# A change to a kernel

A Trainium2 kernel in Tile for eight cores. Each change is traced through the code before it is run; then its result is given, and at the end why.

## The inputs

From the reference program:

~~~python
D_MODEL = 1024
BATCH = 1
SEQ = 1024
DEPTH = 1
N_META = 16
CHUNK = 128
HGRN_HEADS = 4
HGRN_HEAD_DIM = 128
HGRN_WIDTH = HGRN_HEADS * HGRN_HEAD_DIM
CONV_GROUPS = 4
CONV_WIDTH_CH = 512
CONV_K = 3
MIX_WIDTH = HGRN_WIDTH + CONV_WIDTH_CH
IN_PROJ_WIDTH = 4 * HGRN_WIDTH + 3 * CONV_WIDTH_CH
N_EXPERTS = 64
TOP_K = 8
EXPERT_FF = 256
SHARED_FF = 256
ROUTED_SCALE = 2.5
EXPERT_BLOCK = 128
EPS = 1e-6
kernel_name = 'hymba_hgrn2_shortconv_moe'
_drawn_inputs = setup_float32
def setup_float32(seed: int = 0) -> dict:
    key = jax.random.key(0)
    ks = jax.random.split(key, 20)
    nrm = jax.random.normal
    return {
        'x': nrm(ks[0], (BATCH, SEQ, D_MODEL), jnp.float32),
        'meta_tokens': nrm(ks[1], (N_META, D_MODEL), jnp.float32),
        'norm_mix_g': 1.0 + 0.02 * nrm(ks[2], (DEPTH, D_MODEL), jnp.float32),
        'w_in': nrm(ks[3], (DEPTH, D_MODEL, IN_PROJ_WIDTH), jnp.float32) * D_MODEL ** -0.5,
        'lb_table': 0.5 * nrm(ks[4], (DEPTH + 1, HGRN_WIDTH), jnp.float32),
        'hgrn_norm_g': 1.0 + 0.02 * nrm(ks[5], (DEPTH, HGRN_WIDTH), jnp.float32),
        'conv_w': nrm(ks[6], (DEPTH, CONV_K, CONV_WIDTH_CH), jnp.float32) * CONV_K ** -0.5,
        'conv_norm_g': 1.0 + 0.02 * nrm(ks[7], (DEPTH, CONV_WIDTH_CH), jnp.float32),
        'w_out': nrm(ks[8], (DEPTH, MIX_WIDTH, D_MODEL), jnp.float32) * MIX_WIDTH ** -0.5,
        'norm_ffn_g': 1.0 + 0.02 * nrm(ks[9], (DEPTH, D_MODEL), jnp.float32),
        'w_router': nrm(ks[10], (DEPTH, D_MODEL, N_EXPERTS), jnp.float32) * D_MODEL ** -0.5,
        'router_bias': 0.01 * nrm(ks[11], (DEPTH, N_EXPERTS), jnp.float32),
        'w_gate_e': nrm(ks[12], (DEPTH, N_EXPERTS, D_MODEL, EXPERT_FF), jnp.float32) * D_MODEL ** -0.5,
        'w_up_e': nrm(ks[13], (DEPTH, N_EXPERTS, D_MODEL, EXPERT_FF), jnp.float32) * D_MODEL ** -0.5,
        'w_down_e': nrm(ks[14], (DEPTH, N_EXPERTS, EXPERT_FF, D_MODEL), jnp.float32) * EXPERT_FF ** -0.5,
        'w_gate_s': nrm(ks[15], (DEPTH, D_MODEL, SHARED_FF), jnp.float32) * D_MODEL ** -0.5,
        'w_up_s': nrm(ks[16], (DEPTH, D_MODEL, SHARED_FF), jnp.float32) * D_MODEL ** -0.5,
        'w_down_s': nrm(ks[17], (DEPTH, SHARED_FF, D_MODEL), jnp.float32) * SHARED_FF ** -0.5,
        'norm_final_g': 1.0 + 0.02 * nrm(ks[18], (D_MODEL,), jnp.float32),
    }
def setup_float32(seed=0):
    import zlib
    import numpy as np
    out = dict(_drawn_inputs(seed))
    spreads = {}
    factors = {}
    for name, (base, spread) in spreads.items():
        noise = np.random.default_rng([zlib.crc32(name.encode()), seed]).standard_normal(out[name].shape)
        drawn = base * np.exp(spread * noise) if base else spread * noise
        out[name] = __import__('jax').numpy.asarray(drawn.astype(out[name].dtype))
    for name, factor in factors.items():
        out[name] = (out[name] * factor).astype(out[name].dtype)
    return out
def setup_inputs():
    return {k: jnp.asarray(v).astype(jnp.bfloat16) for k, v in setup_float32(0).items()}
~~~

## The kernel

This version passes the check below. Parts that the changes do not touch are left out, as marked.

~~~python
import numpy as np
import concourse.bass as bass
from concourse.libnrt import PhysicalAddress, get_dma_mask_from_physical, logical_to_physical_core_id
from concourse import mybir
from concourse.kernels.custom_comms.mesh import (
    tile_mesh_allgather_device,
    tile_mesh_alltoall_device,
    tile_mesh_reducescatter_device,
)
F32 = mybir.dt.float32
F16 = mybir.dt.float16
BF16 = mybir.dt.bfloat16
U8 = mybir.dt.uint8
U16 = mybir.dt.uint16
U32 = mybir.dt.uint32
I32 = mybir.dt.int32
ACT = mybir.ActivationFunctionType
ALU = mybir.AluOpType
PSUM = bass.MemoryType.PSUM
GROUPS = [list(range(8))]
ALLAX = ("core_a", "core_b", "hbm")
HEADAX = ("core_b", "hbm")
EPS = 1e-6
H = 16
NT = 512
T = H + NT
TOK = 1024
CAP = 192
NCH = CAP // 16
NP = 2
TP = 128 // NP
CP = 1024 // NP
BLK = ((0, 128), (128, CAP - 128))
def input_shard_spec():
    return {
        "w_gate_e": (None, ALLAX, None, None),
        "w_up_e": (None, ALLAX, None, None),
        "w_down_e": (None, ALLAX, None, None),
        "lb_table": (None, HEADAX),
        "hgrn_norm_g": (None, HEADAX),
        "conv_norm_g": (None, HEADAX),
        "conv_w": (None, None, HEADAX),
    }
def _pack(parts, dt):
    off, n, cols = {}, 0, []
    for k, a in parts:
        a = a.reshape(128, -1).astype(dt)
        off[k] = (n, n + a.shape[1])
        n += a.shape[1]
        cols.append(a)
    return np.ascontiguousarray(np.concatenate(cols, 1)), off
def _consts16():
    p = np.arange(128)
    return _pack(
        [
            ("tri", p[:, None] < p[None, :]),
            ("ones", np.ones((128, 128))),
            ("r16", p[:, None] // 8 == p[None, :] % 16),
            ("emask", p[:, None] % 8 == np.arange(8)[None, :]),
            ("tok8", np.repeat(8 * (np.arange(8)[None, :] * 128 + p[:, None] + 1), 8, 1)),
            ("iota16", np.tile(np.repeat(np.arange(16), 8), (128, 8))),
            ("zsel", (np.arange(240)[None, :] == 112 + p[:, None] % 16)),
            ("iotac", np.tile(np.repeat(np.arange(NCH) - 256, 64), (128, 1))),
        ],
        np.float16,
    )
def _consts32():
    p = np.arange(128)
    c = np.arange(NCH)
    return _pack(
        [
            ("psum2", (p[:, None] % TP == p[None, :] % TP)),
            ("cmask", (c[None, :] % 8) == p[:, None] // 16),
            ("dump", np.stack([1025 + p, 1025 + 128 + p % 64], 1)),
        ],
        np.float32,
    )
def kernel(tc, ins, outs):
# ... lines 79 to 93 left out
    part_d = nc.dram_tensor("part_rows", [TOK + CAP, 1024], BF16)
    rows_d = nc.dram_tensor("xn_rows", [TOK, 1024], F16)
    halo_d = nc.dram_tensor("halo_rows", [32, 1024], BF16)
# ... lines 97 to 104 left out
    def after(ins, *deps):
        for d in deps:
            tc.add_manual_dep(
                ins.ins,
                d.ins.name,
                mybir.DependencyInfo(mybir.DependencyClass.Sync, mybir.DependencyReason.DATA),
                reason="pacing",
            )
        return ins
    with ExitStack() as st:
        P = st.enter_context(tc.tile_pool(name="const", bufs=1))
        W = st.enter_context(tc.tile_pool(name="wts", bufs=1))
        MX = ExitStack()
        M = MX.enter_context(tc.tile_pool(name="mix", bufs=1))
        MS = MX.enter_context(tc.tile_pool(name="mixs", bufs=2))
        LD = ExitStack()
# ... lines 121 to 125 left out
        ident = P.tile([128, 128], F16, name="ident")
# ... lines 127 to 129 left out
        for i in range(4):
            t = M.tile([128, 1024], BF16, name=f"xt{i}")
            nc.sync.dma_start(out=t[:], in_=x[bass.ds(s_half * 512 + i * 128, 128), :])
            xt.append(t)
        win = M.tile([128, 8, 7, 128], BF16, name="win")
        win_d = ins["w_in"][0].rearrange("(k p) (g h c) -> p k g h c", p=128, g=7, h=4)
        def load_win(g):
            nc.sync.dma_start(
                out=win[:, :, g, :],
                in_=win_d[:, :, g, bass.ds(s_head, 1), :].rearrange("p k o c -> p k (o c)"),
            )
        load_win(1)
        xh = M.tile([16, 1024], BF16, name="xh")
        nc.sync.dma_start(out=xh[:], in_=halo_d[bass.ds(s_half * 16, 16), :])
        halfm = P.tile([128, 1], F32, name="halfm")
        nc.sync.dma_start(out=halfm[:], in_=half_d[bass.ds(sp, 1)].rearrange("o p c -> (o p) c"))
        vecs = P.tile([32, 128], BF16, name="vecs")
# ... lines 147 to 154 left out
        mask = P.tile([128, 128], U8, name="mask")
        nc.sync.dma_start(out=mask[:], in_=mask_d[:, :])
        xown = P.tile([128, 1024], BF16, name="xown")
        nc.sync.dma_start(out=xown[:], in_=x[bass.ds(sp * 128, 128), :])
        wout = M.tile([128, 8, 1024], BF16, name="wout")
        nc.sync.dma_start(out=wout[:], in_=ins["w_out"][0].rearrange("(k p) n -> p k n", p=128))
        wr = W.tile([128, 8, 64], BF16, name="wr")
        nc.sync.dma_start(out=wr[:], in_=ins["w_router"][0].rearrange("(k p) n -> p k n", p=128))
        gffn = P.tile([128, 1024], BF16, name="gffn")
        nc.sync.dma_start(out=gffn[:], in_=ins["norm_ffn_g"][0:1, :].to_broadcast([128, 1024]))
        rbias = P.tile([128, 64], BF16, name="rbias")
        nc.sync.dma_start(out=rbias[:], in_=ins["router_bias"][0:1, :].to_broadcast([128, 64]))
        k16 = P.tile([128, c16.shape[1]], F16, name="k16")
        nc.sync.dma_start(out=k16[:], in_=c16_d[:, :])
        k32 = P.tile([128, c32.shape[1]], F32, name="k32")
        nc.sync.dma_start(out=k32[:], in_=c32_d[:, :])
        LD.close()
        wgs = W.tile([128, 8, 256], BF16, name="wgs")
        wus = W.tile([128, 8, 256], BF16, name="wus")
        wds = W.tile([128, 2, 1024], BF16, name="wds")
        gfin = P.tile([128, CP], BF16, name="gfin")
        def load_shared(*deps):
            for t, n in ((wgs, "w_gate_s"), (wus, "w_up_s"), (wds, "w_down_s")):
                after(nc.sync.dma_start(out=t[:], in_=ins[n][0].rearrange("(k p) n -> p k n", p=128)), *deps)
        def load_gfin(*deps):
            for c in range(NP):
                after(
                    nc.sync.dma_start(
                        out=gfin[c * TP : (c + 1) * TP, :],
                        in_=ins["norm_final_g"][c * CP : (c + 1) * CP]
                        .rearrange("(o n) -> o n", o=1)
                        .to_broadcast([TP, CP]),
                    ),
                    *deps,
                )
        def zero_rows(p0, p1, *deps):
            zb = z16[:].bitcast(BF16)
            for lo, hi in ((0, TOK // 2), (TOK // 2, TOK), (TOK, TOK + 128))[p0:p1]:
                after(
                    nc.sync.dma_start(
                        out=part_d[lo:hi, :].rearrange("(p r) (h c) -> p (r h) c", p=128, h=2),
                        in_=zb.unsqueeze(1).to_broadcast([128, (hi - lo) // 64, 512]),
                    ),
                    *deps,
                )
            if p1 < 4:
                return
            after(
                nc.sync.dma_start(
                    out=part_d[TOK + 128 :, :].rearrange("p (h c) -> p h c", h=2),
                    in_=zb[0 : CAP - 128].unsqueeze(1).to_broadcast([CAP - 128, 2, 512]),
                ),
                *deps,
            )
        wge, wue, wde = {}, {}, {}
        def load_expert(pool, e, parts, *deps):
            for dst, nm, n in ((wge, "wge", "w_gate_e"), (wue, "wue", "w_up_e"), (wde, "wde", "w_down_e")):
                if nm[1] not in parts:
                    continue
                t = pool.tile([128, 2, 1024] if nm == "wde" else [128, 8, 256], BF16, name=f"{nm}{e}")
                d = nc.sync.dma_start(out=t[:], in_=ins[n][0, e].rearrange("(k p) n -> p k n", p=128))
                after(d, *deps)
                dst[e] = t
        def C16(k):
            return k16[:, o16[k][0] : o16[k][1]]
        def C32(k):
            return k32[:, o32[k][0] : o32[k][1]]
        onesb = P.tile([128, 128], BF16, name="onesb")
        nc.gpsimd.memset(onesb[:], 1.0)
        one1 = P.tile([128, 1], F32, name="one1")
        nc.gpsimd.memset(one1[:], 1.0)
        epst = P.tile([128, 1], F32, name="epst")
        nc.gpsimd.memset(epst[:], EPS)
        z16 = P.tile([128, 512], F16, name="z16")
        nc.gpsimd.memset(z16[:], 0.0)
        h1 = P.tile([128, 1024], F32, name="h1")
        xT2 = P.tile([128, 8, 128], F16, name="xT2")
        xrow = P.tile([128, 1024], F16, name="xrow")
        gates = P.tile([128, 64], F16, name="gates")
        vT = P.tile([128, 32], F32, name="vT")
        gR = P.tile([128, 8, 8], F16, name="gR")
        def rstd_of(ss, n, dst):
            nc.scalar.activation(dst, ss, ACT.Ln, scale=1.0 / n, bias=epst[0 : dst.shape[0], :])
            nc.scalar.activation(dst, dst, ACT.Exp, scale=-0.5)
        with MX:
            xT = M.tile([128, 8, T], F16, name="xT")
            with tc.tile_pool(name="psM", bufs=1, space=PSUM) as ps, tc.manual_schedule(
                engines={mybir.EngineType.PE, mybir.EngineType.Activation, mybir.EngineType.DVE}
            ):
                SPL = ((0, 256), (256, T))
                def warm(n):
                    wps = ps.tile([128, 512], F32, name="b6")
                    for _ in range(n):
                        nc.tensor.matmul(wps[:], lhsT=z16[:, 0:128], rhs=z16[:], start=True, stop=True)
                warm(14)
                hm1 = M.tile([128, 1], F32, name="hm1")
                identb = M.tile([32, 32], BF16, name="identb")
                nc.vector.tensor_copy(identb[:], ident[0:32, 0:32])
                xns = {}
                def norm(i):
                    src = xh if i == 0 else xt[i - 1]
                    n = 16 if i == 0 else 128
                    ss = MS.tile([128, 1], F32, name="ss", bufs=4)
                    sq = MS.tile([128, 1024], BF16, name="sq", bufs=1)
                    nc.scalar.activation(sq[0:n, :], src[0:n, :], ACT.Square, accum_out=ss[0:n, :])
                    rs = MS.tile([128, 1], F32, name="rs", bufs=4)
                    rstd_of(ss[0:n, :], 1024, rs[0:n, :])
                    xns[i] = (src, n, rs)
                def scale(i):
                    src, n, rs = xns[i]
                    xn = MS.tile([128, 1024], F16, name="xn", bufs=3)
                    nc.vector.tensor_scalar_mul(xn[0:n, :], src[0:n, :], rs[0:n, :])
                    xns[i] = (xn, n)
                def trans(i, bank):
                    xn, n = xns[i]
                    pt = ps.tile([128, 8, 128], F16, name=bank)
                    for k in range(8):
                        nc.tensor.transpose(pt[:, k, 0:n], xn[0:n, k * 128 : (k + 1) * 128], ident[0:n, 0:n])
                    xns[i] = (pt, n)
                def evac(i):
                    pt, n = xns[i]
                    c0 = NT if i == 0 else (i - 1) * 128
                    nc.vector.tensor_tensor(
                        xT[:, :, c0 : c0 + n],
                        pt[:, :, 0:n],
                        vT[:, 0:8].unsqueeze(2).to_broadcast([128, 8, n]),
                        op=ALU.mult,
                    )
                pjt = {}
                def proj_half(g, j):
                    if j == 0:
                        pjt[g] = ps.tile([128, 2, 512], F32, name="pp", bufs=2)
                    a0, a1 = SPL[j]
                    for k in range(8):
                        nc.tensor.matmul(
                            pjt[g][:, j, 0 : a1 - a0],
                            lhsT=win[:, k, g, :],
                            rhs=xT[:, k, a0:a1],
                            start=(k == 0),
                            stop=(k == 7),
                        )
# ... lines 296 to 299 left out
                pv = ps.tile([128, 32], BF16, name="b5")
# ... lines 301 to 320 left out
                lb = M.tile([128, 4], F32, name="lb")
# ... lines 322 to 329 left out
                def proj(g):
                    proj_half(g, 0)
                    proj_half(g, 1)
                    return pjt[g]
                def tokens(t, g, fn):
                    for j, (a0, a1) in enumerate(((0, 256), (256, NT))):
                        fn(t[:, a0:a1], pjt[g][:, j, 0:256])
                ez = M.tile([128, T], F32, name="ez")
                lf = M.tile([128, T], F32, name="lf")
                kk = M.tile([128, T], F32, name="kk")
                b = M.tile([128, 1 + NT], F32, name="b")
                bh = M.tile([128, H], F32, name="bh")
                nc.gpsimd.memset(b[:, 0:1], 0.0)
                def decays(j):
                    a0, a1 = SPL[j]
                    nc.scalar.activation(ez[:, a0:a1], pjt[1][:, j, 0 : a1 - a0], ACT.Exp, scale=-1.0)
                    nc.scalar.activation(ez[:, a0:a1], ez[:, a0:a1], ACT.Ln, bias=one1[:])
                    nc.scalar.activation(ez[:, a0:a1], ez[:, a0:a1], ACT.Exp, scale=-1.0)
                    nc.scalar.activation(lf[:, a0:a1], ez[:, a0:a1], ACT.Ln, scale=omlb, bias=lbf)
                def keys(j):
                    a0, a1 = SPL[j]
                    nc.vector.tensor_tensor_scan(
                        b[:, 1 + a0 : 1 + min(a1, NT)],
                        one1[:, 0:1].to_broadcast([128, min(a1, NT) - a0]),
                        lf[:, a0 : min(a1, NT)],
                        0.0 if j == 0 else b[:, a0 : a0 + 1],
                        op0=ALU.mult,
                        op1=ALU.add,
                    )
                    nc.vector.tensor_scalar(kk[:, a0:a1], ez[:, a0:a1], nomlb, omlb, op0=ALU.mult, op1=ALU.add)
# ... lines 360 to 364 left out
                pvt = ps.tile([128, 4, 128], F32, name="b5")
# ... lines 366 to 374 left out
                pvh = ps.tile([16, 128], F32, name="b6")
# ... lines 376 to 388 left out
                q = M.tile([128, NT], F32, name="q")
                tokens(q, 0, lambda o, i_: nc.scalar.copy(o, i_))
                qx = q[:]
                vv = M.tile([128, 4, 128], F16, name="vv")
                nc.scalar.copy(vv[:], pvt[:])
                vh = M.tile([16, 128], F16, name="vh")
                nc.scalar.copy(vh[:], pvh[:])
                proj(5)
                ed = M.tile([128, T], F32, name="ed")
# ... lines 398 to 405 left out
                LV = (64, 32, 16)
                lev = {}
                for L in LV:
# ... lines 409 to 411 left out
                    ek = M.tile([128, nb, L], F32, name=f"ek{L}")
                    eq = M.tile([128, nb, L], F32, name=f"eq{L}")
                    nc.gpsimd.tensor_tensor(eq[:], bv[:, :, 1, :], ref, op=ALU.subtract)
                    lev[L] = (ek, eq, nb, bv, ref)
                def lev_sub(L):
                    ek, eq, nb, bv, ref = lev[L]
                    nc.vector.tensor_tensor(ek[:], ref, bv[:, :, 0, :], op=ALU.subtract)
                def lev_exp(L):
                    ek, eq, nb, bv, ref = lev[L]
                    nc.scalar.activation(ek[:], ek[:], ACT.Exp)
                    nc.scalar.activation(eq[:], eq[:], ACT.Exp)
                def lev_mul(L):
                    ek, eq, nb, bv, ref = lev[L]
                    kv = kx.rearrange("p (n a l) -> p n a l", a=2, l=L)
                    qv = qx.rearrange("p (n a l) -> p n a l", a=2, l=L)
                    kt_ = M.tile([128, nb, L], F16, name=f"kt{L}")
                    qt_ = M.tile([128, nb, L], F16, name=f"qt{L}")
                    g_k = nc.vector.tensor_mul(kt_[:], ek[:], kv[:, :, 0, :])
                    nc.gpsimd.tensor_mul(qt_[:], eq[:], qv[:, :, 1, :])
                    if L == 16:
                        zero_rows(0, 4, g_k)
                        load_expert(W, 0, "gu", g_k)
                    return kt_, qt_
                dcc = M.tile([128, 2, 4], F32, name="dcc")
# ... lines 436 to 438 left out
                kh = M.tile([128, T], F16, name="kh")
                nc.vector.tensor_mul(kh[:], ed[:], kk[:])
                nc.scalar.activation(dcc[:], dcc[:], ACT.Exp)
                pkt = ps.tile([128, 5, 128], F16, name="b6")
# ... lines 443 to 447 left out
                khT = M.tile([128, 5, 128], F16, name="khT")
                nc.vector.tensor_copy(khT[:, 0:4, :], pkt[:, 0:4, :])
                nc.vector.tensor_copy(khT[0:16, 4, :], pkt[0:16, 4, :])
                u = M.tile([128, 2 + NT], F32, name="u")
# ... lines 452 to 457 left out
                ekd = M.tile([128, 32, 16], F32, name="ekd")
                eqd = M.tile([128, 32, 16], F32, name="eqd")
                nc.vector.tensor_tensor(ekd[:], ref, bv, op=ALU.subtract)
                pdS = ps.tile([128, 4, 128], F32, name="b5")
                pdh = ps.tile([128, 128], F32, name="b7")
# ... lines 463 to 466 left out
                S = M.tile([128, 5, 128], F32, name="S")
                S16 = M.tile([128, 128], F16, name="S16")
# ... lines 469 to 478 left out
                stR = M.tile([128, 8, 128], F16, name="stR")
# ... lines 480 to 484 left out
                qe = M.tile([128, 4, 128], F32, name="qe")
# ... lines 486 to 491 left out
                pA = ps.tile([128, 4, 128], F32, name="b8")
# ... lines 493 to 514 left out
                qh = M.tile([128, 4, 128], F16, name="qh")
                nc.gpsimd.tensor_mul(qh[:], qe[:], qx.rearrange("p (c t) -> p c t", c=4))
                yc = M.tile([128, NT], F32, name="yc")
                nc.scalar.mul(yc[:], u[:, 0:NT], vT[:, 20:21])
                pD = ps.tile([128, 4, 128], F32, name="b7")
# ... lines 520 to 523 left out
                Sc = M.tile([128, 4, 128], F16, name="Sc")
# ... lines 525 to 534 left out
                def groupnorm(pss, src, n, dst):
                    sq = MS.tile([128, NT], BF16, name="gsq")
                    nc.scalar.activation(sq[:], src, ACT.Square)
                    nc.tensor.matmul(pss[:], lhsT=onesb[:], rhs=sq[:], start=True, stop=True)
                    nc.scalar.activation(dst, pss[:], ACT.Ln, scale=1.0 / n, bias=epst[:])
                    nc.scalar.activation(dst, dst, ACT.Exp, scale=-0.5)
                pcn = ps.tile([128, NT], F32, name="b6")
                rc = M.tile([128, NT], F32, name="rc")
                groupnorm(pcn, yc[:], 128, rc[:])
                eg = M.tile([128, NT], F32, name="eg")
# ... lines 545 to 547 left out
                Sin = M.tile([128, 128], F32, name="Sin")
# ... lines 549 to 551 left out
                Sall = M.tile([128, 4, 128], F16, name="Sall")
# ... lines 553 to 556 left out
                pO = ps.tile([128, 4, 128], F32, name="b5")
# ... lines 558 to 562 left out
                ro = M.tile([128, NT], F32, name="ro")
                pcn2 = ps.tile([128, NT], F32, name="b8")
                groupnorm(pcn2, pOf, 128, ro[:])
                yS = M.tile([128, 8, 2, 128], F16, name="yS")
# ... lines 567 to 580 left out
                oe = M.tile([128, NT], F32, name="oe")
# ... lines 582 to 594 left out
                yR = M.tile([128, 8, 256], F16, name="yR")
# ... lines 596 to 598 left out
            yL = M.tile([128, 4, 2, 128], F16, name="yL")
# ... lines 600 to 602 left out
            with tc.tile_pool(name="psD", bufs=1, space=PSUM) as psD:
                po = psD.tile([128, 2, 512], F32, name="po")
                ss2 = M.tile([128, 2], F32, name="ss2")
                sq = M.tile([128, 1024], BF16, name="sq2")
# ... lines 607 to 620 left out
                ss = MS.tile([128, 1], F32, name="ssx")
                nc.vector.tensor_add(ss[:], ss2[:, 0:1], ss2[:, 1:2])
                rs = MS.tile([128, 1], F32, name="rsx")
                rstd_of(ss[:], 1024, rs[:])
                pt = psD.tile([128, 8, 128], F16, name="pt")
# ... lines 626 to 633 left out
                pl = psD.tile([128, 64], F32, name="pl")
                for k in range(8):
                    nc.tensor.matmul(pl[:], lhsT=xT2[:, k, :], rhs=wr[:, k, :], start=(k == 0), stop=(k == 7))
                sc = M.tile([128, 64], F32, name="sc")
# ... lines 638 to 640 left out
                sb = M.tile([128, 64], F32, name="sb")
                nc.vector.tensor_add(sb[:], sc[:], rbias[:])
                t8 = M.tile([128, 8], F32, name="t8")
                nc.vector.max(t8[:], sb[:])
                rp = M.tile([128, 64], F32, name="rp")
                nc.vector.match_replace(rp[:], t8[:], sb[:], -1e30)
                mk = M.tile([128, 64], F32, name="mk")
                nc.vector.tensor_tensor(mk[:], rp[:], sb[:], op=ALU.is_lt)
                gsum = M.tile([128, 1], F32, name="gsum")
# ... lines 650 to 654 left out
        with tc.tile_pool(name="moe", bufs=1) as Q, tc.tile_pool(name="moes", bufs=2) as QS:
            with tc.collective(replica_groups=GROUPS, shared_outs=[gR[:], rows_d[:, :]], sems=2) as cc:
# ... lines 657 to 664 left out
                )
                cc.wait_inc(cc.sems[0], i0, acquire=[gR[:]])
                cc.wait_inc(cc.sems[1], i1, acquire=[rows_d[:, :]])
            tc.keep_in_program_order(nc.scalar.preload_act_table_set("silu_and_others"))
            rowi = Q.tile([128, 2, 8], U32, name="rowi")
            rowg = Q.tile([128, 2, 8], U32, name="rowg")
            RW = Q.tile([128, 2, 2, 8], F32, name="RW")
            with tc.tile_pool(name="psI", bufs=1, space=PSUM) as psI:
                ps = psI.tile([128, 4, 128], F32, name="pgu0")
# ... lines 674 to 683 left out
                sl = Q.tile([128, 2, 128], F32, name="sl")
                nc.scalar.activation(sl[:], ps[:, 0:2, :], ACT.Silu)
                hs = Q.tile([128, 2, 128], BF16, name="hs")
                nc.vector.tensor_tensor(hs[:], sl[:], ps[:, 2:4, :], op=ALU.mult)
                pd = psI.tile([128, 2, 512], F32, name="pds")
# ... lines 689 to 698 left out
                Ms = Q.tile([128, 8, 8], F16, name="Ms")
# ... lines 700 to 702 left out
                xrt = [
                    [Q.tile([128, 1024], F16, name=f"xr{b_}_{i}") for b_ in range(2)] for i in range(3)
                ]
                hbuf = [Q.tile([128, 2, 256], BF16, name=f"h_{i}") for i in range(2)]
# ... lines 707 to 710 left out
                pp = psI.tile([128, 8, 8], F32, name="pp")
# ... lines 712 to 720 left out
                pn = psI.tile([1, 8, 8], F32, name="pn")
                nc.tensor.matmul(pn[:], lhsT=C16("ones")[:, 0:1], rhs=Ms[:], start=True, stop=True)
                pos = Q.tile([128, 64], I32, name="pos")
# ... lines 724 to 731 left out
                jp = Q.tile([128, 64], I32, name="jp")
                nc.vector.tensor_scalar(jp[:], pos[:], 15, None, op0=ALU.bitwise_and)
                jc = Q.tile([128, 64], I32, name="jc")
                nc.vector.tensor_scalar(jc[:], pos[:], 4, None, op0=ALU.arith_shift_right)
                j16 = Q.tile([128, 2, 64], F16, name="j16")
                nc.vector.tensor_copy(j16[:, 0, :], jp[:])
                nc.vector.tensor_copy(j16[:, 1, :], jc[:])
                def tab(k, n):
                    return C16(k).rearrange("p (i q) -> p i q", i=n)
                A = Q.tile([128, 8, 16, 8], F16, name="A")
# ... lines 742 to 747 left out
                B0 = Q.tile([128, NCH, 64], F16, name="B0")
# ... lines 749 to 751 left out
                B = Q.tile([128, 2, NCH, 64], F16, name="B")
# ... lines 753 to 761 left out
                pD = psI.tile([128, 2, NCH, 8], F32, name="pDi")
# ... lines 763 to 770 left out
                Dm = Q.tile([128, 2, NCH, 8], F16, name="Dm")
# ... lines 772 to 777 left out
                pL = psI.tile([128, 2, NCH, 8], F32, name="pL")
                g_pl = nc.tensor.matmul(pL[:], lhsT=C16("r16"), rhs=Dm[:], start=True, stop=True)
                wps = psI.tile([128, 512], F32, name="wps")
                for _ in range(11):
                    after(nc.tensor.matmul(wps[:], lhsT=z16[:, 0:128], rhs=z16[:], start=True, stop=True), g_pl)
                LM = Q.tile([128, 2, 8, NCH], F32, name="LM")
# ... lines 784 to 791 left out
                t3 = Q.tile([128, 2, 8], F32, name="t3")
                nc.vector.tensor_scalar(t3[:], RW[:, 0], 0.125, -1.0, op0=ALU.mult, op1=ALU.add)
                g_rw = nc.vector.tensor_scalar_max(rowg[:], t3[:], 0.0)
                t2 = Q.tile([128, 2, 8], F32, name="t2")
# ... lines 796 to 803 left out
                g_li = nc.vector.tensor_tensor(rowi[:], t3[:], t2[:], op=ALU.add)
                g_h1 = after(
                    nc.vector.tensor_tensor(h1[:], h1[:], pds[:].rearrange("p a b -> p (a b)"), op=ALU.add), g_li
                )
                hsp = Q.tile([128, 2, 1024], BF16, name="hsp")
                after(nc.gpsimd.tensor_copy(hsp[:, 0], h1[:]), g_h1)
                nc.gpsimd.tensor_sub(hsp[:, 1], h1[:], hsp[:, 0])
                zselb = Q.tile([128, 240], BF16, name="zselb")
                after(nc.gpsimd.tensor_copy(zselb[:], C16("zsel")), g_h1)
                identb2 = Q.tile([128, 128], BF16, name="identb2")
                after(nc.gpsimd.tensor_copy(identb2[:], ident[:]), g_h1)
                load_expert(W, 3, "ud", g_h1)
                load_gfin(g_h1)
                cnt = Q.tile([1, 8], F32, name="cnt")
                nc.vector.reduce_sum(cnt[:], pn[:].rearrange("p t e -> p e t"), axis=mybir.AxisListType.X)
                cmx = Q.tile([1, 1], F32, name="cmx")
                nc.vector.reduce_max(cmx[:], cnt[:], axis=mybir.AxisListType.X)
                over = Q.tile([1, 1], I32, name="over")
                nc.vector.tensor_scalar(over[:], cmx[:], float(CAP), None, op0=ALU.is_gt)
            with tc.tile_pool(name="psE", bufs=1, space=PSUM) as psE:
# ... lines 824 to 827 left out
                def gather(e):
                    xr[e] = []
                    for b_, (r0, n) in enumerate(BLK):
                        g = xrt[e % 3][b_]
                        nc.gpsimd.indirect_dma_start(
                            out=g[0:n, :],
                            out_offset=None,
                            in_=rows_d[:, :],
                            in_offset=bass.IndirectOffsetOnAxis(ap=rowg[0:n, b_, e : e + 1], axis=0),
                            compute_op=ALU.bypass,
                        )
                        xr[e].append(g)
                def transp(e):
                    g = QS.tile([128, 8, CAP], F16, name="xg")
                    for h in range(2):
                        pt = psE.tile([128, 4, 2, 128], F16, name=f"pt{h}")
# ... lines 844 to 858 left out
                def gate_up(e):
                    pg = psE.tile([128, 2, CAP], F32, name="pg")
                    pu = psE.tile([128, 2, CAP], F32, name="pu")
# ... lines 862 to 871 left out
                    s_ = QS.tile([128, 2, CAP], F32, name="s_")
# ... lines 873 to 878 left out
                def down(e):
                    for b_, (r0, n) in enumerate(BLK):
                        pd = psF.tile([128, 2, 512], F32, name=f"pd{b_}")
                        for j in range(2):
                            for f in range(2):
                                nc.tensor.matmul(
                                    pd[:, j, :],
                                    lhsT=hx[e][:, f, r0 : r0 + 128],
                                    rhs=wde[e][:, f, j * 512 : (j + 1) * 512],
                                    start=(f == 0),
                                    stop=(f == 1),
                                )
                        ye = QS.tile([128, 1024], BF16, name=f"ye{b_}")
                        g_ = RW[0:n, 1, b_, e : e + 1]
                        if b_ == 0:
                            nc.vector.tensor_scalar_mul(ye[0:n, :], pd[0:n].rearrange("p a b -> p (a b)"), g_)
                        else:
                            nc.scalar.mul(ye[0:n, :], pd[0:n].rearrange("p a b -> p (a b)"), g_)
                        sc_ = nc.gpsimd.indirect_dma_start(
                            out=part_d[:, :],
                            out_offset=bass.IndirectOffsetOnAxis(ap=rowi[0:n, b_, e : e + 1], axis=0),
                            in_=ye[0:n, :],
                            in_offset=None,
                            compute_op=ALU.add,
                        )
                        if b_ == 1:
                            tc.declare_no_dep(sc_.ins, first.ins, reason="the two row blocks of an expert are disjoint")
                        else:
                            first = sc_
                def overflow():
                    gO = Q.tile([128, 8, 8], F32, name="gO")
# ... lines 910 to 917 left out
                    fx = Q.tile([128, 8, 2, 512], F16, name="aR")
                    for tt in range(8):
                        rt = Q.tile([128, 2, 1024], F16, name="sqf")
                        nc.sync.dma_start(out=rt[:, 0, :], in_=rows_d[tt * 128 : tt * 128 + 128, :])
                        for h in range(2):
                            pt = psE.tile([128, 4, 2, 128], F16, name=f"pt{h}")
# ... lines 924 to 932 left out
                    for hf in range(2):
                        acc = [
                            Q.tile([128, 1024], F32, name=n_) for n_ in ("wge5", "wue5", "wde5", "wge6")
# ... lines 936 to 938 left out
                        for e in range(8):
# ... lines 940 to 944 left out
                            ):
                                t = Q.tile([128, i_, 2048 // i_], BF16, name=n_)
# ... lines 947 to 950 left out
                            pf = [psE.tile([128, 2, 512], F32, name=f"pd{i_}") for i_ in range(2)]
# ... lines 952 to 961 left out
                            s_ = Q.tile([128, 2, 512], F32, name="wue6")
                            nc.scalar.activation(s_[:], pf[0][:], ACT.Silu)
                            h_ = Q.tile([128, 2, 512], BF16, name="of")
                            nc.vector.tensor_tensor(h_[:], s_[:], pf[1][:], op=ALU.mult)
                            for i_ in range(4):
                                for j in range(2):
                                    po = psE.tile([128, 512], F32, name=f"pt{j}")
                                    for f in range(2):
# ... lines 970 to 975 left out
                                        )
                                    aj = acc[i_][:, j * 512 : (j + 1) * 512]
                                    nc.vector.scalar_tensor_tensor(
                                        aj, po[:], gO[:, hf * 4 + i_, e : e + 1], aj, op0=ALU.mult, op1=ALU.add
                                    )
                        for i_ in range(4):
                            ob = Q.tile([128, 2, 1024], BF16, name="sqf")
                            nc.vector.tensor_copy(ob[:, 0, :], acc[i_][:])
                            r0 = hf * 512 + i_ * 128
                            nc.sync.dma_start(out=part_d[r0 : r0 + 128, :], in_=ob[:, 0, :])
                for e in range(3):
                    gather(e)
# ... lines 988 to 1003 left out
                for e in range(8):
# ... lines 1005 to 1011 left out
                    if e == 5:
                        oA = [Q.tile([128, 4, CP], BF16, name=n_) for n_ in ("wge4", "wue4", "wde4", "wge5")]
                        for t in oA:
                            nc.vector.memset(t[:], 0.0)
            aR = Q.tile([128, NP, 8 // NP, 1024], BF16, name="aR")
            part_q = part_d[0:TOK, :].rearrange("(s q g p) c -> q s g p c", s=8, q=NP, p=16)
            with tc.collective(replica_groups=GROUPS, shared_outs=[aR[:]], sems=NP) as cc:
                incs = [
                    cc.remote_dma_broadcast_einops(
# ... lines 1021 to 1027 left out
                for q in range(NP):
                    cc.wait_inc(cc.sems[q], incs[q], acquire=[aR[:, q]])
            tc.keep_in_program_order(nc.scalar.preload_act_table_set("natural_log_exp_and_others"))
            ofs = []
            with tc.tile_pool(name="psG", bufs=1, space=PSUM) as psG, tc.manual_schedule(
                engines={mybir.EngineType.PE, mybir.EngineType.DVE, mybir.EngineType.Activation}
            ):
                wp = psG.tile([128, 512], F32, name="wp")
                pr = [psG.tile([128, CP], F32, name=f"pr{q}") for q in range(NP)]
                pq = [psG.tile([128, 1], F32, name=f"pq{q}") for q in range(NP)]
                def warm2(n):
                    for _ in range(n):
                        nc.tensor.matmul(wp[:], lhsT=z16[:, 0:128], rhs=z16[:], start=True, stop=True)
                for q in range(NP):
                    nc.tensor.matmul(pr[q][:], lhsT=z16[:, 0:128], rhs=z16[:, 0:CP], start=True, stop=False)
                    for c in range(NP):
                        for i_ in range(2):
                            nc.tensor.matmul(
                                pr[q][c * TP : (c + 1) * TP, :],
                                lhsT=identb2[:, q * TP : (q + 1) * TP],
                                rhs=hsp[:, i_, c * CP : (c + 1) * CP],
                                start=False,
                                stop=False,
                            )
                warm2(24)
                for q in range(NP):
                    n_g = 8 // NP
                    for c in range(NP):
                        for g in range(n_g):
                            m0 = 112 - c * TP - 16 * g
                            nc.tensor.matmul(
                                pr[q][:],
                                lhsT=zselb[:, m0 : m0 + 128],
                                rhs=aR[:, q, g, c * CP : (c + 1) * CP],
                                start=False,
                                stop=(c == NP - 1 and g == n_g - 1),
                            )
                    sq = Q.tile([128, CP], BF16, name=f"sqq{q}")
                    ss = Q.tile([128, 1], F32, name=f"ssq{q}")
                    nc.scalar.activation(sq[:], pr[q][:], ACT.Square, accum_out=ss[:])
                    hg = Q.tile([128, CP], F32, name=f"hg{q}")
                    nc.vector.tensor_mul(hg[:], pr[q][:], gfin[:])
                    nc.tensor.matmul(pq[q][:], lhsT=C32("psum2"), rhs=ss[:], start=True, stop=True)
                    rs = Q.tile([128, 1], F32, name=f"rsq{q}")
                    rstd_of(pq[q][:], 1024, rs[:])
                    of = Q.tile([128, CP], BF16, name=f"of{q}")
                    nc.vector.tensor_scalar_mul(of[:, 0 : CP // 2], hg[:, 0 : CP // 2], rs[:])
                    nc.scalar.mul(of[:, CP // 2 :], hg[:, CP // 2 :], rs[:])
                    ofs.append(of)
            with tc.collective(replica_groups=GROUPS, shared_outs=[t[:] for t in oA], sems=NP) as cc:
                for arm in tc.SwitchCoreId([mybir.EngineType.Pool]):
                    rank = arm.logical % 8
                    first = arm.logical - rank
                    def phys(r):
                        return logical_to_physical_core_id(first + r, arm.node_id_4, trn_type="TRN2")
                    dst = PhysicalAddress.from_phys(phys(0))
                    for q in range(NP):
                        cc.remote_dma(
                            oA[2 * q + rank // 4][:, rank % 4, :],
# ... lines 1087 to 1089 left out
                            routing_id=dst.rid,
                            dma_engine_mask=get_dma_mask_from_physical(phys(rank), phys(0)),
                        )
                    if rank == 0:
                        for q in range(NP):
                            cc.wait_inc(
                                cc.sems[q],
                                sum(get_dma_mask_from_physical(phys(r), phys(0)).bit_count() for r in range(8)),
                                acquire=[t[:] for t in oA[2 * q : 2 * q + 2]],
                            )
            out_v = out[0].rearrange("(r q t) (g c) -> q g t r c", r=8, q=NP, g=NP)
            for q in range(NP):
                for i in range(2):
                    for c in range(NP):
                        nc.sync.dma_start(
                            out=out_v[q, c][:, 4 * i : 4 * i + 4, :],
                            in_=oA[2 * q + i][c * TP : (c + 1) * TP],
                        )
~~~

## The check

Each version is built for the chip and then run in the instruction-level simulator with its race detector on. The run must end, and the outputs must be finite and agree with the reference within bounds. A version can fail by a data race, a semaphore race, a deadlock, NaN or inf, wrong values, a read of memory that it has not written, or a refusal by the build. The simulator fills memory that was never written with NaN and refuses most reads of bytes that still belong to an earlier tile. Tile gives a tile its slot at its first write; tiles of one tag take their slots in the order in which the code first writes them, while other ready work may be reordered; a deadlock over slots is found when the kernel is built.

## Change 1, to the kernel above

~~~diff
--- before.py
+++ after.py
@@ -27,9 +27,10 @@
 TOK = 1024
 CAP = 192
 NCH = CAP // 16
-NP = 2
+NP = 4
 TP = 128 // NP
 CP = 1024 // NP
+ZS = NP * 16 * (8 // NP - 1) + NP - 1
 BLK = ((0, 128), (128, CAP - 128))
 def input_shard_spec():
     return {
@@ -59,7 +60,12 @@
             ("emask", p[:, None] % 8 == np.arange(8)[None, :]),
             ("tok8", np.repeat(8 * (np.arange(8)[None, :] * 128 + p[:, None] + 1), 8, 1)),
             ("iota16", np.tile(np.repeat(np.arange(16), 8), (128, 8))),
-            ("zsel", (np.arange(240)[None, :] == 112 + p[:, None] % 16)),
+            ("zsel", np.arange(128 + ZS)[None, :] == ZS + NP * (p[:, None] % 16)),
+            (
+                "isel",
+                (np.arange(127 + NP)[None, None, :] == NP - 1 + NP * (p[:, None, None] % TP))
+                & (p[:, None, None] // TP == np.arange(NP)[None, :, None]),
+            ),
             ("iotac", np.tile(np.repeat(np.arange(NCH) - 256, 64), (128, 1))),
         ],
         np.float16,
@@ -69,7 +75,7 @@
     c = np.arange(NCH)
     return _pack(
         [
-            ("psum2", (p[:, None] % TP == p[None, :] % TP)),
+            ("psum2", (p[:, None] // NP == p[None, :] // NP)),
             ("cmask", (c[None, :] % 8) == p[:, None] // 16),
             ("dump", np.stack([1025 + p, 1025 + 128 + p % 64], 1)),
         ],
@@ -180,7 +186,7 @@
             for c in range(NP):
                 after(
                     nc.sync.dma_start(
-                        out=gfin[c * TP : (c + 1) * TP, :],
+                        out=gfin[c::NP, :],
                         in_=ins["norm_final_g"][c * CP : (c + 1) * CP]
                         .rearrange("(o n) -> o n", o=1)
                         .to_broadcast([TP, CP]),
@@ -805,13 +811,6 @@
                 g_h1 = after(
                     nc.vector.tensor_tensor(h1[:], h1[:], pds[:].rearrange("p a b -> p (a b)"), op=ALU.add), g_li
                 )
-                hsp = Q.tile([128, 2, 1024], BF16, name="hsp")
-                after(nc.gpsimd.tensor_copy(hsp[:, 0], h1[:]), g_h1)
-                nc.gpsimd.tensor_sub(hsp[:, 1], h1[:], hsp[:, 0])
-                zselb = Q.tile([128, 240], BF16, name="zselb")
-                after(nc.gpsimd.tensor_copy(zselb[:], C16("zsel")), g_h1)
-                identb2 = Q.tile([128, 128], BF16, name="identb2")
-                after(nc.gpsimd.tensor_copy(identb2[:], ident[:]), g_h1)
                 load_expert(W, 3, "ud", g_h1)
                 load_gfin(g_h1)
                 cnt = Q.tile([1, 8], F32, name="cnt")
@@ -917,7 +916,7 @@
                     )
                     fx = Q.tile([128, 8, 2, 512], F16, name="aR")
                     for tt in range(8):
-                        rt = Q.tile([128, 2, 1024], F16, name="sqf")
+                        rt = Q.tile([128, 2, 1024], F16, name="hsp")
                         nc.sync.dma_start(out=rt[:, 0, :], in_=rows_d[tt * 128 : tt * 128 + 128, :])
                         for h in range(2):
                             pt = psE.tile([128, 4, 2, 128], F16, name=f"pt{h}")
@@ -961,7 +960,7 @@
                                         )
                             s_ = Q.tile([128, 2, 512], F32, name="wue6")
                             nc.scalar.activation(s_[:], pf[0][:], ACT.Silu)
-                            h_ = Q.tile([128, 2, 512], BF16, name="of")
+                            h_ = Q.tile([128, 2, 512], BF16, name="wde6")
                             nc.vector.tensor_tensor(h_[:], s_[:], pf[1][:], op=ALU.mult)
                             for i_ in range(4):
                                 for j in range(2):
@@ -979,7 +978,7 @@
                                         aj, po[:], gO[:, hf * 4 + i_, e : e + 1], aj, op0=ALU.mult, op1=ALU.add
                                     )
                         for i_ in range(4):
-                            ob = Q.tile([128, 2, 1024], BF16, name="sqf")
+                            ob = Q.tile([128, 2, 1024], BF16, name="hsp")
                             nc.vector.tensor_copy(ob[:, 0, :], acc[i_][:])
                             r0 = hf * 512 + i_ * 128
                             nc.sync.dma_start(out=part_d[r0 : r0 + 128, :], in_=ob[:, 0, :])
@@ -1009,8 +1008,16 @@
                     down(e)
                     if e + 3 < 8:
                         gather(e + 3)
+                    if e == 2:
+                        hsp = Q.tile([128, 2, 1024], BF16, name="hsp")
+                        nc.vector.tensor_copy(hsp[:, 0], h1[:])
+                        nc.vector.tensor_sub(hsp[:, 1], h1[:], hsp[:, 0])
+                        zselb = Q.tile([128, 128 + ZS], BF16, name="zselb")
+                        nc.vector.tensor_copy(zselb[:], C16("zsel"))
+                        iselb = Q.tile([128, NP, 127 + NP], BF16, name="iselb")
+                        nc.vector.tensor_copy(iselb[:].rearrange("p a b -> p (a b)"), C16("isel"))
                     if e == 5:
-                        oA = [Q.tile([128, 4, CP], BF16, name=n_) for n_ in ("wge4", "wue4", "wde4", "wge5")]
+                        oA = [Q.tile([128, 8, CP], BF16, name=n_) for n_ in ("wge4", "wue4", "wde4", "wge5")]
                         for t in oA:
                             nc.vector.memset(t[:], 0.0)
             aR = Q.tile([128, NP, 8 // NP, 1024], BF16, name="aR")
@@ -1034,19 +1041,18 @@
             ):
                 wp = psG.tile([128, 512], F32, name="wp")
                 pr = [psG.tile([128, CP], F32, name=f"pr{q}") for q in range(NP)]
-                pq = [psG.tile([128, 1], F32, name=f"pq{q}") for q in range(NP)]
+                pqt = psG.tile([128, NP], F32, name="pq")
                 def warm2(n):
                     for _ in range(n):
                         nc.tensor.matmul(wp[:], lhsT=z16[:, 0:128], rhs=z16[:], start=True, stop=True)
                 for q in range(NP):
-                    nc.tensor.matmul(pr[q][:], lhsT=z16[:, 0:128], rhs=z16[:, 0:CP], start=True, stop=False)
                     for c in range(NP):
                         for i_ in range(2):
                             nc.tensor.matmul(
-                                pr[q][c * TP : (c + 1) * TP, :],
-                                lhsT=identb2[:, q * TP : (q + 1) * TP],
+                                pr[q][:],
+                                lhsT=iselb[:, q, NP - 1 - c : NP - 1 - c + 128],
                                 rhs=hsp[:, i_, c * CP : (c + 1) * CP],
-                                start=False,
+                                start=(c == 0 and i_ == 0),
                                 stop=False,
                             )
                 warm2(24)
@@ -1054,7 +1060,7 @@
                     n_g = 8 // NP
                     for c in range(NP):
                         for g in range(n_g):
-                            m0 = 112 - c * TP - 16 * g
+                            m0 = ZS - c - NP * 16 * g
                             nc.tensor.matmul(
                                 pr[q][:],
                                 lhsT=zselb[:, m0 : m0 + 128],
@@ -1067,9 +1073,9 @@
                     nc.scalar.activation(sq[:], pr[q][:], ACT.Square, accum_out=ss[:])
                     hg = Q.tile([128, CP], F32, name=f"hg{q}")
                     nc.vector.tensor_mul(hg[:], pr[q][:], gfin[:])
-                    nc.tensor.matmul(pq[q][:], lhsT=C32("psum2"), rhs=ss[:], start=True, stop=True)
+                    nc.tensor.matmul(pqt[:, q : q + 1], lhsT=C32("psum2"), rhs=ss[:], start=True, stop=True)
                     rs = Q.tile([128, 1], F32, name=f"rsq{q}")
-                    rstd_of(pq[q][:], 1024, rs[:])
+                    rstd_of(pqt[:, q : q + 1], 1024, rs[:])
                     of = Q.tile([128, CP], BF16, name=f"of{q}")
                     nc.vector.tensor_scalar_mul(of[:, 0 : CP // 2], hg[:, 0 : CP // 2], rs[:])
                     nc.scalar.mul(of[:, CP // 2 :], hg[:, CP // 2 :], rs[:])
@@ -1083,7 +1089,7 @@
                     dst = PhysicalAddress.from_phys(phys(0))
                     for q in range(NP):
                         cc.remote_dma(
-                            oA[2 * q + rank // 4][:, rank % 4, :],
+                            oA[q][:, rank, :],
                             ofs[q][:],
                             remote_sem=cc.sems[q],
                             pid=dst.pnc,
@@ -1095,13 +1101,8 @@
                             cc.wait_inc(
                                 cc.sems[q],
                                 sum(get_dma_mask_from_physical(phys(r), phys(0)).bit_count() for r in range(8)),
-                                acquire=[t[:] for t in oA[2 * q : 2 * q + 2]],
+                                acquire=[oA[q][:]],
                             )
-            out_v = out[0].rearrange("(r q t) (g c) -> q g t r c", r=8, q=NP, g=NP)
+            out_v = out[0].rearrange("(r q t) (g c) -> q (t g) r c", r=8, q=NP, g=NP)
             for q in range(NP):
-                for i in range(2):
-                    for c in range(NP):
-                        nc.sync.dma_start(
-                            out=out_v[q, c][:, 4 * i : 4 * i + 4, :],
-                            in_=oA[2 * q + i][c * TP : (c + 1) * TP],
-                        )
+                nc.sync.dma_start(out=out_v[q], in_=oA[q][:])
~~~

### Trace

1. The hunks, in order.
- Constants: `NP` 2→4, so `TP`=32 and `CP`=256. `ZS` = 4·16·(2−1)+3 = 67.
- `zsel` becomes 195 columns, and `isel` is new with 4·131 = 524 columns. `psum2` now groups partitions by `p // NP`.
- `load_gfin` writes `gfin[c::NP, :]`.
- `hsp`, `zselb` and `identb2` leave the psI block. `hsp`, `zselb` and the new `iselb` are made on the Vector engine at e == 2.
- In `overflow`, tag `sqf` becomes `hsp` and tag `of` becomes `wde6`.
- `oA` is four tiles [128,8,256] under the same four tags.
- psG: four `pr` tiles and one `pqt`. The zero matmul goes, and the `iselb` products start the group.
- The last exchange sends to `oA[q][:, rank, :]`, and the output is one DMA per q.

2. Does `isel` have the right shape and values? The two terms are (128,1,131) and (128,4,1), which broadcast to (128,4,131); `_pack` flattens that to 524, and `iselb` is [128,4,131]. The slice `NP - 1 - c : NP - 1 - c + 128` is 3..131 for c=0 and 0..128 for c=3, all within 131. For c, a one sits at column m with m+3−c = 3+4(p%32), so m = 4(p%32)+c, only for p//32 == q. Token q·32+t, chunk c therefore lands on row 4t+c. First trip q=0,c=0: p=0→row 0, p=31→row 124. Last trip q=3,c=3: p=96→row 3, p=127→row 127. Every row is reached once over c.

3. Does `zsel` send the received partial sums to the same rows? m0 = 67−c−64g runs from 67 (c=0,g=0) through 2 (c=1,g=1) to 0 (c=3,g=1); the end m0+128 is at most 195. The one is at m = 4(p%16)+c+64g = 4(16g+p%16)+c. `part_q` splits a token as (s q g p) with 8·4·2·16 = 1024, so within q the token index is t = 16g+p, giving row 4t+c. This matches step 2, and p//16 is summed as the eight senders. Lines 1021 to 1027, the broadcast's arguments, are left out.

4. Slices now begin at odd element offsets, such as m0=67 or 131+2. Is that legal? The Trainium skill's SBUF page asks for a multiple of the element size, and bf16 needs only 2 bytes. In `k16`, `isel` and `iotac` also shift to odd elements because 195 is odd; at 2 bytes each they remain legal.

5. Removing the zeroing matmul: what now opens the group? The first is `start=(c == 0 and i_ == 0)` on `pr[q][:]`, with 128 output partitions and 256 columns, so all of `pr[q]` is written and its bits set. The next seven have start False and the same full region. After `warm2(24)`, which goes to `wp`'s own bank, eight `zselb` matmuls add, and c=3,g=1 stops. No other group opens in a `pr` bank. The former 64-partition pieces are gone, so the accumulation covers one region throughout.

6. PSUM space in psG: `wp` one bank, four `pr` of 1 KiB each padded to a bank, `pqt` one bank: six of eight. Sharing `pqt` raises a question: can the PE write of column q+1 clear or collide with ACT's Ln reading column q? Each product is a single matmul with start and stop. `start` clears bits, not data, as the skill's PSUM page says, so column q's value stays. The collision would need unordered access to one bank; both accesses are to one Tile tensor, and Tile serializes two engines in one bank of one tensor. ACT's Ln q depends only on matmul q, and matmul q+1 on Square q+1, which follows Ln q in ACT's queue. No cycle forms.

7. Normalisation: `ss` holds each row's 256-column sum of squares. `psum2` adds rows 4t..4t+3, the four chunks of token t, and 1/1024 is the full width. `gfin[c::NP]` names rows c, c+4, …, 32 rows for each c (c=3 ends at 127), matching `to_broadcast([TP, CP])`. The four DMAs cover all 128 rows before `hg` reads. Dim 0 carries the partition step of 4, so no later dim moves across partitions. The one-row step rule on the SBUF page is for compute engines; this is a DMA.

8. Moved writes. `hsp` is read only in psG, after the loop, and e == 2 always occurs. `h1` has been written by `g_h1`. Copy and subtraction are SBUF operands on the Vector engine, all starting at partition 0, and Tile orders the read of `hsp[:, 0]` behind its write. `zselb` and `iselb` are likewise written whole. `identb2` has no printed reader left.

9. Tag `hsp` with one slot: could `overflow`'s `rt` wait for the late `hsp`? That happens only if `overflow` is traced after e == 2, since `hsp` is held until psG. The call is in left-out lines. One printed constraint helps: `overflow` writes `acc` under `wge5`, and `oA` takes `wge5` at e == 5 and holds it to the output DMA, so in the passing code the call precedes that. It also needs `wge6` and `wue6`; likely it stands before those loads. Early placement fits; then `rt` and `ob` are released inside `overflow` before `hsp` is first written. With the old placement of `hsp` the reuse would have blocked, and the move goes with it.

10. Tag `wde6`: `h_` is 2 KiB in a 4 KiB slot. Its neighbour `s_` already uses `wue6`, so the same ordering against expert 6 plausibly holds. Lines 940 to 947, which name the weight tiles, are left out; whether one is `wde6` cannot be read.

11. Space: `sqf` (4 KiB) and `of` (2 KiB) go; `iselb` and `isel` add about 1 KiB each. `oA` stays 8·256·2 = 4096 bytes per tile, the size of `wge4`, `wue4`, `wde4`, `wge5`. `sqq`, `hg` and `of` totals are unchanged.

12. Last exchange: `ofs[q]` is [128,256], and so is `oA[q][:, rank, :]`. Each sem q gets increments from eight ranks, and rank 0 waits for their sum, acquiring `oA[q]` alone. The memsets cover the tiles on other ranks. In `out_v`, t steps 1024 and g steps 256 with count 4, so (t g) merges to step 256, count 128: partition 4t+g holds token t, chunk g, as in step 2. Shapes [128,8,256] agree on both sides.

13. Weighing: the row mapping 4t+c is consistent from `iselb` and `zselb` through `gfin`, `psum2` and `out_v`. No printed line gives a fault. The riskiest new access is `hsp` sharing its slot with `overflow`'s tiles; the `wge5` reuse by `oA` bounds the call's place, and writing `hsp` inside the loop puts it later. Residual risk is in unseen lines and in four semaphores per collective. The forecast is that the version passes.

Verdict before the run: it passes the check (chance of passing: 80 in 100).

### Result

The version passed the check.

## Why change 1 passed

A near version read memory that it had not written, or went out of bounds:

~~~text
concourse.bass_interp.WorkerFailure: Worker process crashed during simulation: 1 (exit code 1), 2 (exit code 1), 3 (exit code 1), 4 (exit code 1), 5 (exit code 1), 6 (exit code 1), 7 (exit code 1), 8 (exit code 1)
Worker 1 raised ValueError: gfin_164: access pattern [[1024, 32], [1, 1024]] at element offset 0, with 2-byte elements, spans bytes [0, 2048) of each partition, counted from the tensor's first byte there, but the tensor's bytes there are [0, 512). On trn2 a run past the end does not wrap into the next partition: it lands on whatever is allocated after the tensor in the same one. Keep the access inside the tensor, or allocate one tensor that covers the whole range
[cut]
~~~

From that version to this one:

~~~diff
--- before.py
+++ after.py
@@ -184,13 +184,14 @@
                 after(nc.sync.dma_start(out=t[:], in_=ins[n][0].rearrange("(k p) n -> p k n", p=128)), *deps)
         def load_gfin(*deps):
-            after(
-                nc.sync.dma_start(
-                    out=gfin[:].rearrange("(t g) c -> t g c", g=NP),
-                    in_=ins["norm_final_g"]
-                    .rearrange("(o g c) -> o g c", o=1, g=NP)
-                    .to_broadcast([TP, NP, CP]),
-                ),
-                *deps,
-            )
+            for c in range(NP):
+                after(
+                    nc.sync.dma_start(
+                        out=gfin[c::NP, :],
+                        in_=ins["norm_final_g"][c * CP : (c + 1) * CP]
+                        .rearrange("(o n) -> o n", o=1)
+                        .to_broadcast([TP, CP]),
+                    ),
+                    *deps,
+                )
         def zero_rows(p0, p1, *deps):
             zb = z16[:].bitcast(BF16)
~~~

The place most easily broken is the gain vector's layout. Output rows now hold token t, chunk c on partition 4t+c, so `gfin` needs chunk c on partitions c, c+4, and so on: 32 rows for each of four chunks.

The near version wrote this in one DMA through `gfin[:].rearrange("(t g) c -> t g c", g=NP)`. There dim 0 steps 4·256 = 1024 elements, and g and c merge into a run of 1024. The message prints that pattern, `[[1024, 32], [1, 1024]]`, spanning 2048 bytes where a row of `gfin` has 256·2 = 512. The rule comes from the message, and the Trainium skill's DMA page agrees: partitions come from dim 0 only, and a run past the row does not wrap into the next partition.

This version loops over c with `out=gfin[c::NP, :]`. The step of four partitions sits in dim 0, each row takes 256 elements, and the four DMAs cover all 128 partitions.

The other layout lines agree with 4t+c: the `iselb` and `zselb` slices, `psum2` grouping by `p // NP`, and `(t g)` in `out_v`. PSUM fits because one `pqt` replaces a `pq` per q: six banks, where four separate `pq` tiles would make nine of eight.

The trace in hindsight. The forecast was right. Step 7 decided it: it saw that `gfin[c::NP]` keeps the partition step in dim 0, the point on which the near version failed. Step 13 still ranked the `hsp` slot as riskiest.

Step 8 has one false phrase, "`hsp` is read only in psG": `nc.vector.tensor_sub(hsp[:, 1], h1[:], hsp[:, 0])` reads it at e == 2 as well, as the same step goes on to say. Step 10 says that lines 940 to 947 are left out, but lines 945 and 946 are printed; those left out there are 940 to 944 and 947 to 950. The other numbers recount correctly.

Steps 9 and 10 rested on inference about the unprinted call of `overflow` and its weight tiles. Step 3 left the broadcast's arguments open, and step 13 the unseen lines and the four semaphores per collective. The pass settles that the build finds no slot deadlock there and that the values agree in the simulator. It settles nothing about the chip.

To carry over. When a layout change interleaves chunks across partitions, write out each SBUF-side DMA pattern and check that the partition step is in dim 0 and that the later dims stay within one row's bytes.
